# Streaming the expert weights in paired ring slots with row-interleaved layouts, and the matching column order of the token rows and activations

A Trainium2 kernel in raw Bass, reviewed for correctness before it was run.

## The reference

~~~python
import math, functools
import jax, jax.numpy as jnp
from jax import lax
import numpy as np
D_MODEL = 1024
BATCH = 1
SEQ = 256
DEPTH = 1
DEC_BATCH = 8
DEC_SEQ = 1
PAST_LEN = 2048
PAGE_SIZE = 128
RET_HEADS = 4
RET_DK = 128
RET_DV = 256
RET_QK_W = RET_HEADS * RET_DK
RET_V_W = RET_HEADS * RET_DV
RET_CHUNK = 128
ROPE_BASE = 10000.0
GDN_HEADS = 8
GDN_DK = 128
GDN_DV = 128
GDN_QK_W = GDN_HEADS * GDN_DK
GDN_V_W = GDN_HEADS * GDN_DV
GDN_CHUNK = 64
CONV_W = 4
CONV_CH = 2 * GDN_QK_W + GDN_V_W
IN_SPLITS = (RET_QK_W, RET_QK_W, RET_V_W, RET_V_W, CONV_CH, GDN_V_W, GDN_HEADS, GDN_HEADS, D_MODEL, D_MODEL)
IN_WIDTH = sum(IN_SPLITS)
N_EXPERTS = 32
TOP_K = 4
D_FF = D_MODEL
SWIGLU_LIMIT = 7.0
SWIGLU_ALPHA = 1.702
MOE_BLOCK = 128
NORM_EPS = 1e-6
kernel_name = "hybrid_retention_gdn_moe_step"
def rms_normalize(x):
    xf = x.astype(jnp.float32)
    return xf * lax.rsqrt(jnp.mean(xf * xf, axis=-1, keepdims=True) + NORM_EPS)
def rmsnorm(x, w):
    return (rms_normalize(x) * w.astype(jnp.float32)).astype(x.dtype)
def l2norm(x):
    return x * lax.rsqrt(jnp.sum(x * x, axis=-1, keepdims=True) + NORM_EPS)
def rotary(x, pos):
    half = x.shape[-1] // 2
    inv = 1.0 / (ROPE_BASE ** (jnp.arange(half, dtype=jnp.float32) / half))
    ang = pos.astype(jnp.float32)[:, None] * inv[None, :]
    cos = jnp.cos(ang)[None, :, None, :]
    sin = jnp.sin(ang)[None, :, None, :]
    x1, x2 = x[..., :half], x[..., half:]
    return jnp.concatenate([x1 * cos - x2 * sin, x1 * sin + x2 * cos], axis=-1)
def chunk_scan(step, s0, seqs, chunk):
    B, H, L = seqs[0].shape[:3]
    c = chunk if L % chunk == 0 else L
    n = L // c
    xs = tuple(jnp.moveaxis(a.reshape((B, H, n, c) + a.shape[3:]), 2, 0) for a in seqs)
    s, ys = lax.scan(step, s0, xs)
    ys = jnp.moveaxis(ys, 0, 2)
    return s, ys.reshape((B, H, L) + ys.shape[4:])
def retention_step(lg, S, xs):
    q, k, v = xs
    c = q.shape[2]
    idx = jnp.arange(c, dtype=jnp.float32)
    diff = idx[:, None] - idx[None, :]
    causal = diff >= 0
    dmask = jnp.where(causal[None], jnp.exp(jnp.where(causal, diff, 0.0)[None] * lg[:, None, None]), 0.0)
    inner = jnp.einsum('bhid,bhjd->bhij', q, k) * dmask[None]
    q_dec = q * jnp.exp((idx + 1.0)[None, :] * lg[:, None])[None, :, :, None]
    o = jnp.einsum('bhij,bhje->bhie', inner, v) + jnp.einsum('bhid,bhde->bhie', q_dec, S)
    k_dec = k * jnp.exp((c - 1.0 - idx)[None, :] * lg[:, None])[None, :, :, None]
    S_new = S * jnp.exp(c * lg)[None, :, None, None] + jnp.einsum('bhjd,bhje->bhde', k_dec, v)
    return S_new, o
def gdn_step(S, xs):
    q, k, v, g, beta = xs
    c = q.shape[2]
    G = jnp.cumsum(g, axis=-1)
    diff = G[..., :, None] - G[..., None, :]
    lower = jnp.tril(jnp.ones((c, c), dtype=bool))
    strict = jnp.tril(jnp.ones((c, c), dtype=bool), -1)
    decay = jnp.exp(jnp.where(lower, diff, -jnp.inf))
    kb = k * beta[..., None]
    A = jnp.einsum('bhid,bhjd->bhij', kb, k) * jnp.where(strict, decay, 0.0)
    eye = jnp.eye(c, dtype=jnp.float32)
    rhs = jnp.concatenate([v * beta[..., None], kb * jnp.exp(G)[..., None]], axis=-1)
    sol = lax.linalg.triangular_solve(A + eye, rhs, left_side=True, lower=True, unit_diagonal=True)
    u, w = sol[..., :GDN_DV], sol[..., GDN_DV:]
    v_new = u - jnp.einsum('bhik,bhkv->bhiv', w, S)
    attn = jnp.einsum('bhik,bhjk->bhij', q, k) * decay
    o = jnp.einsum('bhik,bhkv->bhiv', q * jnp.exp(G)[..., None], S) + jnp.einsum('bhij,bhjv->bhiv', attn, v_new)
    G_last = G[..., -1:]
    S_new = S * jnp.exp(G_last)[..., None] + jnp.einsum('bhik,bhiv->bhkv', k * jnp.exp(G_last - G)[..., None], v_new)
    return S_new, o
def token_mixer(h, pos, s_ret, s_gdn, s_conv, w_in, conv_w, a_log, dt_bias, gdn_norm_w,
                w_branch_a, w_branch_b, w_out):
    B, L, _ = h.shape
    dt = h.dtype
    f32 = jnp.float32
    p = h @ w_in
    split_idx = np.cumsum(IN_SPLITS)[:-1].tolist()
    q_r, k_r, v_r, g_r, qkv_g, z_g, a_g, b_g, gate_a, gate_b = jnp.split(p, split_idx, axis=-1)
    tr = lambda a: jnp.swapaxes(a, 1, 2)
    lg = jnp.log1p(-jnp.exp2(-5.0 - jnp.arange(RET_HEADS, dtype=f32)))
    q = rotary(q_r.reshape(B, L, RET_HEADS, RET_DK).astype(f32), pos)
    k = rotary(k_r.reshape(B, L, RET_HEADS, RET_DK).astype(f32), pos) * (RET_DK ** -0.5)
    v = v_r.reshape(B, L, RET_HEADS, RET_DV).astype(f32)
    s_ret_new, o = chunk_scan(functools.partial(retention_step, lg), s_ret.astype(f32),
                              (tr(q), tr(k), tr(v)), RET_CHUNK)
    o = rms_normalize(tr(o)).reshape(B, L, RET_V_W)
    o_ret = (o * jax.nn.silu(g_r.astype(f32))).astype(dt)
    xc = jnp.concatenate([s_conv.astype(dt), qkv_g], axis=1)
    acc = xc[:, 0:L].astype(f32) * conv_w[0].astype(f32)
    for i in range(1, CONV_W):
        acc = acc + xc[:, i:i + L].astype(f32) * conv_w[i].astype(f32)
    s_conv_new = xc[:, L:]
    u = jax.nn.silu(acc)
    qg, kg, vg = jnp.split(u, [GDN_QK_W, 2 * GDN_QK_W], axis=-1)
    qg = l2norm(qg.reshape(B, L, GDN_HEADS, GDN_DK)) * (GDN_DK ** -0.5)
    kg = l2norm(kg.reshape(B, L, GDN_HEADS, GDN_DK))
    vg = vg.reshape(B, L, GDN_HEADS, GDN_DV)
    g = -jnp.exp(a_log.astype(f32)) * jax.nn.softplus(a_g.astype(f32) + dt_bias.astype(f32))
    beta = jax.nn.sigmoid(b_g.astype(f32))
    s_gdn_new, og = chunk_scan(gdn_step, s_gdn.astype(f32),
                               (tr(qg), tr(kg), tr(vg), tr(g), tr(beta)), GDN_CHUNK)
    og = rms_normalize(tr(og)) * gdn_norm_w.astype(f32)
    og = og * jax.nn.silu(z_g.astype(f32).reshape(B, L, GDN_HEADS, GDN_DV))
    o_gdn = og.reshape(B, L, GDN_V_W).astype(dt)
    ya = o_ret @ w_branch_a
    yb = o_gdn @ w_branch_b
    m = jax.nn.sigmoid(gate_a) * ya + jax.nn.sigmoid(gate_b) * yb
    return m @ w_out, s_ret_new, s_gdn_new, s_conv_new
def moe_ffn(h, w_router, b_router, w_gate_up, b_gate_up, w_down, b_down):
    B, L, D = h.shape
    T = B * L
    f32 = jnp.float32
    x2 = h.reshape(T, D)
    logits = x2.astype(f32) @ w_router.astype(f32) + b_router.astype(f32)
    top_v, top_i = lax.top_k(logits, TOP_K)
    gate = jax.nn.softmax(top_v, axis=-1)
    n = T * TOP_K
    flat_e = top_i.reshape(n).astype(jnp.int32)
    flat_w = gate.reshape(n)
    flat_t = jnp.arange(n, dtype=jnp.int32) // TOP_K
    order = jnp.argsort(flat_e)
    se = flat_e[order]
    counts = jnp.bincount(flat_e, length=N_EXPERTS)
    start = jnp.cumsum(counts) - counts
    pcounts = (counts + MOE_BLOCK - 1) // MOE_BLOCK * MOE_BLOCK
    pend = jnp.cumsum(pcounts)
    pstart = pend - pcounts
    dest = pstart[se] + (jnp.arange(n, dtype=jnp.int32) - start[se])
    R = (-(-n // MOE_BLOCK) + N_EXPERTS) * MOE_BLOCK
    nb = R // MOE_BLOCK
    rows_t = jnp.full((R,), T, dtype=jnp.int32).at[dest].set(flat_t[order])
    rows_w = jnp.zeros((R,), f32).at[dest].set(flat_w[order])
    block_e = jnp.minimum(jnp.searchsorted(pend, jnp.arange(nb, dtype=jnp.int32) * MOE_BLOCK, side='right'),
                          N_EXPERTS - 1)
    xs = jnp.concatenate([x2, jnp.zeros((1, D), x2.dtype)], axis=0)[rows_t].reshape(nb, MOE_BLOCK, D)
    def expert_block(args):
        xb, e = args
        hb = (xb @ w_gate_up[e] + b_gate_up[e]).astype(f32)
        glu = jnp.minimum(hb[:, :D_FF], SWIGLU_LIMIT)
        lin = jnp.clip(hb[:, D_FF:], -SWIGLU_LIMIT, SWIGLU_LIMIT)
        act = (glu * jax.nn.sigmoid(SWIGLU_ALPHA * glu) * (lin + 1.0)).astype(xb.dtype)
        return act @ w_down[e] + b_down[e]
    ys = lax.map(expert_block, (xs, block_e))
    out = jnp.zeros((T + 1, D), f32).at[rows_t].add(ys.reshape(R, D).astype(f32) * rows_w[:, None])
    return out[:T].reshape(B, L, D).astype(h.dtype)
def decoder_layer(x, pos, s_ret, s_gdn, s_conv, attn_norm_w, w_in, conv_w, a_log, dt_bias, gdn_norm_w,
                  w_branch_a, w_branch_b, w_out, ffn_norm_w, w_router, b_router, w_gate_up, b_gate_up,
                  w_down, b_down):
    mix, sr, sg, sc = token_mixer(rmsnorm(x, attn_norm_w), pos, s_ret, s_gdn, s_conv, w_in, conv_w, a_log,
                                  dt_bias, gdn_norm_w, w_branch_a, w_branch_b, w_out)
    x = x + mix
    x = x + moe_ffn(rmsnorm(x, ffn_norm_w), w_router, b_router, w_gate_up, b_gate_up, w_down, b_down)
    return x, sr, sg, sc
def setup_inputs(seed: int = 0) -> dict:
    key = jax.random.key(seed)
    ks = jax.random.split(key, 24)
    f32 = jnp.float32
    def nrm(k, shape, scale):
        return jax.random.normal(k, shape, f32) * scale
    x_prompt = nrm(ks[0], (BATCH, SEQ, D_MODEL), 1.0)
    x_sample = nrm(ks[1], (DEC_BATCH, DEC_SEQ, D_MODEL), 1.0)
    state_ret = nrm(ks[2], (DEPTH, DEC_BATCH, RET_HEADS, RET_DK, RET_DV), RET_DK ** -0.5)
    state_gdn = nrm(ks[3], (DEPTH, DEC_BATCH, GDN_HEADS, GDN_DK, GDN_DV), GDN_DK ** -0.5)
    state_conv = nrm(ks[4], (DEPTH, DEC_BATCH, CONV_W - 1, CONV_CH), 1.0)
    attn_norm_w = 1.0 + nrm(ks[5], (DEPTH, D_MODEL), 0.02)
    w_in = nrm(ks[6], (DEPTH, D_MODEL, IN_WIDTH), D_MODEL ** -0.5)
    conv_w = nrm(ks[7], (DEPTH, CONV_W, CONV_CH), CONV_W ** -0.5)
    a_log = jnp.log(jax.random.uniform(ks[8], (DEPTH, GDN_HEADS), f32, 1.0, 16.0))
    dtv = jnp.exp(jax.random.uniform(ks[9], (DEPTH, GDN_HEADS), f32, math.log(1e-3), math.log(1e-1)))
    dt_bias = dtv + jnp.log(-jnp.expm1(-dtv))
    gdn_norm_w = 1.0 + nrm(ks[10], (DEPTH, GDN_DV), 0.02)
    w_branch_a = nrm(ks[11], (DEPTH, RET_V_W, D_MODEL), RET_V_W ** -0.5)
    w_branch_b = nrm(ks[12], (DEPTH, GDN_V_W, D_MODEL), GDN_V_W ** -0.5)
    w_out = nrm(ks[13], (DEPTH, D_MODEL, D_MODEL), D_MODEL ** -0.5)
    ffn_norm_w = 1.0 + nrm(ks[14], (DEPTH, D_MODEL), 0.02)
    w_router = nrm(ks[15], (DEPTH, D_MODEL, N_EXPERTS), D_MODEL ** -0.5)
    b_router = nrm(ks[16], (DEPTH, N_EXPERTS), 0.01)
    w_gate_up = nrm(ks[17], (DEPTH, N_EXPERTS, D_MODEL, 2 * D_FF), D_MODEL ** -0.5)
    b_gate_up = nrm(ks[18], (DEPTH, N_EXPERTS, 2 * D_FF), 0.01)
    w_down = nrm(ks[19], (DEPTH, N_EXPERTS, D_FF, D_MODEL), D_FF ** -0.5)
    b_down = nrm(ks[20], (DEPTH, N_EXPERTS, D_MODEL), 0.01)
    final_norm_w = 1.0 + nrm(ks[21], (D_MODEL,), 0.02)
    return {"x_prompt": x_prompt, "x_sample": x_sample, "state_ret": state_ret, "state_gdn": state_gdn,
            "state_conv": state_conv, "attn_norm_w": attn_norm_w, "w_in": w_in, "conv_w": conv_w,
            "a_log": a_log, "dt_bias": dt_bias, "gdn_norm_w": gdn_norm_w, "w_branch_a": w_branch_a,
            "w_branch_b": w_branch_b, "w_out": w_out, "ffn_norm_w": ffn_norm_w, "w_router": w_router,
            "b_router": b_router, "w_gate_up": w_gate_up, "b_gate_up": b_gate_up, "w_down": w_down,
            "b_down": b_down, "final_norm_w": final_norm_w}
def reference(x_prompt, x_sample, state_ret, state_gdn, state_conv, attn_norm_w, w_in, conv_w, a_log, dt_bias,
              gdn_norm_w, w_branch_a, w_branch_b, w_out, ffn_norm_w, w_router, b_router, w_gate_up, b_gate_up,
              w_down, b_down, final_norm_w):
    f32 = jnp.float32
    Bp, Lp = x_prompt.shape[0], x_prompt.shape[1]
    pos_p = jnp.arange(Lp, dtype=jnp.int32)
    pos_s = PAST_LEN + jnp.arange(x_sample.shape[1], dtype=jnp.int32)
    z_ret = jnp.zeros((Bp, RET_HEADS, RET_DK, RET_DV), f32)
    z_gdn = jnp.zeros((Bp, GDN_HEADS, GDN_DK, GDN_DV), f32)
    z_conv = jnp.zeros((Bp, CONV_W - 1, CONV_CH), x_prompt.dtype)
    xp, xs = x_prompt, x_sample
    rp, gp, cp, rs, gs, cs = [], [], [], [], [], []
    for l in range(DEPTH):
        lw = (attn_norm_w[l], w_in[l], conv_w[l], a_log[l], dt_bias[l], gdn_norm_w[l], w_branch_a[l],
              w_branch_b[l], w_out[l], ffn_norm_w[l], w_router[l], b_router[l], w_gate_up[l], b_gate_up[l],
              w_down[l], b_down[l])
        xp, a1, a2, a3 = decoder_layer(xp, pos_p, z_ret, z_gdn, z_conv, *lw)
        xs, b1, b2, b3 = decoder_layer(xs, pos_s, state_ret[l], state_gdn[l], state_conv[l], *lw)
        rp.append(a1); gp.append(a2); cp.append(a3)
        rs.append(b1); gs.append(b2); cs.append(b3)
    y_prompt = rmsnorm(xp, final_norm_w)
    y_sample = rmsnorm(xs, final_norm_w)
    ret_prompt = jnp.stack(rp).astype(state_ret.dtype)
    gdn_prompt = jnp.stack(gp).astype(state_gdn.dtype)
    conv_prompt = jnp.stack(cp).astype(state_conv.dtype)
    ret_sample = jnp.stack(rs).astype(state_ret.dtype)
    gdn_sample = jnp.stack(gs).astype(state_gdn.dtype)
    conv_sample = jnp.stack(cs).astype(state_conv.dtype)
    return (y_prompt, y_sample, ret_prompt, gdn_prompt, conv_prompt, ret_sample, gdn_sample, conv_sample)
_drawn_inputs = setup_inputs
def setup_inputs(seed=0):
    import zlib
    import numpy as np
    out = dict(_drawn_inputs(seed))
    spreads = {}
    factors = {'b_gate_up': 8.0, 'b_down': 8.0, 'final_norm_w': 2.749}
    for name, (base, spread) in spreads.items():
        noise = np.random.default_rng([zlib.crc32(name.encode()), seed]).standard_normal(out[name].shape)
        drawn = base * np.exp(spread * noise) if base else spread * noise
        out[name] = __import__('jax').numpy.asarray(drawn.astype(out[name].dtype))
    for name, factor in factors.items():
        out[name] = (out[name] * factor).astype(out[name].dtype)
    return out
~~~

## The kernel before

This version passed the check below.

Parts that the change does not touch are left out, as marked.

~~~python
from contextlib import ExitStack
import numpy as np
import concourse.bass as bass
from concourse import mybir
ALU = mybir.AluOpType
ACT = mybir.ActivationFunctionType
F32 = mybir.dt.float32
U32 = mybir.dt.uint32
I32 = mybir.dt.int32
AX = mybir.AxisListType
P = 128
D = 1024
KT = D // P
NB, PAST = 8, 2048
TOK = 256 + NB
TILES = [(0, P), (1, P), (2, NB)]
RH, RDV = 4, 256
GH = 8
CCH = 3 * GH
EPS = 1e-6
IN_W = 9232
NF = 32
WCOL = (4096, 4608, 3072, 3584, 5120, 5632, 6144, 6656, 2048, 2560, 0, 512, 1024, 1536, 7184, 7696, 8208, 8720)
BLOCKS = [8 + t if t < 8 else t - 8 if t < 16 else t for t in range(CCH)]
NBASE = 16
PW = 2048
PREG = 73728
AB = 7168
NE, TOPK, SLOTS = 32, 4, 64
NM = -(-TOK // SLOTS)
NEXTRA = (TOK * TOPK - NE) // SLOTS
CHUNKS = [("gate_up", 0, k) for k in range(KT)]
for b in range(1, NE - 1):
    CHUNKS += ([("gate_up", b, k) for k in range(4)] + [("down", b - 1, k) for k in range(2)]
               + [("gate_up", b, k) for k in range(4, 6)] + [("down", b - 1, k) for k in range(2, 4)]
               + [("gate_up", b, k) for k in range(6, 8)])
CHUNKS += [("gate_up", NE - 1, k) for k in range(KT)]
CHUNKS += [("down", b, k) for b in (NE - 2, NE - 1) for k in range(4)]
PLACE = {c: i for i, c in enumerate(CHUNKS)}
RING = 16
LOGG = [float(np.log1p(-np.exp2(np.float32(-5.0 - h)))) for h in range(RH)]
C_ID, C_INC, C_ONE, C_D4 = 0, P, 2 * P, 3 * P
C_SLOT = C_D4 + 32
C_J = C_SLOT + P
C_QV = C_J + NEXTRA
C_NEG = C_QV + NE * (NM - 1)
C_DM = C_NEG + P
C_TRIG = C_DM + RH * P
C_QDT = C_TRIG + 3 * 2 * 2 * 64
C_KD = C_QDT + RH * P
C_DIAG = C_KD + RH
C_GAM = C_DIAG + NB * NB
C_NC = C_GAM + 1
def constants():
    t = np.zeros((P, C_NC), np.float64)
    i = np.arange(P)
    row, col = i[:, None], i[None, :]
    t[:, C_ID:C_ID + P] = row == col
    t[:, C_INC:C_INC + P] = row <= col
# ... lines 60 to 67 left out
    for c, _ in TILES:
        pos = (i + P * c if c < 2 else np.full(P, PAST)).astype(np.float32)
        ang = (pos[:, None] * inv[None, :]).astype(np.float32).astype(np.float64)
        for cs, f in enumerate((np.cos, np.sin)):
# ... lines 72 to 80 left out
def build_layer(nc, d, o):
    with ExitStack() as ctx:
# ... lines 83 to 92 left out
        def sem(name):
            return ctx.enter_context(nc.semaphore(name))
        def bank(i):
            return ctx.enter_context(nc.psum_tensor(f"bank{i}", [P, 512], F32))
        wreg = base[0]
        base[0] += 96 * 1024
        wslot = [at(f"wslot{u}", wreg + 16384 * u, [P, KT, 512]) for u in range(2)]
        scr = wreg + 32768
        xtok = at("xtok", scr, [P, 3, D])
        sqx = at("sqx", scr + 12288, [P, D])
        sqx2 = at("sqx2", scr + 16384, [NB, D])
        dg = at("dg", scr + 20480, [P, 3, P])
        abp = at("abp", scr + 23104, [P, TOK])
        ut0 = wreg + 65536
        uT = at("uT", ut0, [P, CCH, TOK])
        raw = at("raw", ut0 + 25600, [P, 2, 259])
        p0 = base[0]
        Pt = new("Pt", [P, 2, PW])
        ps0 = base[0]
        base[0] = p0 + PREG
        xr0 = base[0]
        XT = new("XT", [P, KT, TOK])
        base[0] = xr0 + 12288
        ht0 = base[0]
        HT = new("HT", [P, KT, TOK])
        k0 = base[0]
        K = new("K", [P, C_NC])
# ... lines 120 to 146 left out
        GT = at("GT", p0 + 67968, [2 * GH, 2, P])
# ... lines 148 to 168 left out
        Sr = at("Sr", ps0, [P, RH, RDV])
        oq = [at(f"oq{c}", p0 + 8192 * c, [P, KT, P]) for c in range(2)]
        rr = [at(f"rr{c}", p0 + 8192 * c, [P, RH, P]) for c in range(2)]
        Ssr = [at(f"Ssr{u}", scr + 8192 * u, [P, 2, RH, RDV]) for u in range(4)]
        TU = at("TU", ps0 + 25088, [P, 2, 2, GH, 64])
# ... lines 174 to 187 left out
        oqd = at("oqd", ut0 + 32032, [P, KT, NB])
        mb = [p0 + 32768]
        def mnew(name, shape, dt=F32):
            n = 4
# ... lines 192 to 194 left out
            mb[0] += -(-n // 32) * 32
            assert mb[0] <= p0 + PREG, mb[0]
            return t
        hrow = mnew("hrow", [P, 3, D])
        Lg, gt, eq, sel, ex = [mnew(n, [P, 3, NE]) for n in ("Lg", "gt", "eq", "sel", "ex")]
        mx = mnew("mx", [P, 3, 8])
        red = mnew("red", [P, 3])
        Z = mnew("Z", [P, 3, NE])
        R0 = mnew("R0", [P, 3, NE])
        R = mnew("R", [P, 3, NM * NE])
        cnt = mnew("cnt", [1, NE])
        NX = NE * (NM - 1)
# ... lines 207 to 209 left out
        O = mnew("O", [P, 3, SLOTS])
        Ow = mnew("Ow", [P, 3, P])
        ct0 = mb[0]
        CT = mnew("CT", [P, 2 * P + 32])
        xw0 = mb[0]
        xg, glu, lin, xT = [mnew(n, [P, 512]) for n in ("xg", "glu", "lin", "xT")]
        mb[0] += 256
        XwT = at("XwT", xw0, [P, KT, TOK])
        sqt = at("sqt", p0 + 32768, [P, 2, TOK])
        lgc = at("lgc", ct0, [64, TOK])
        bgb = mnew("bgb", [P, 2, 512])
        XC = 4
        xcmp, xtmp = [at(n, xr0 + 2048 * i, [1, XC, NX]) for i, n in enumerate(("xcmp", "xtmp"))]
        WN = at("WN", xr0, [P, D])
        wr, br = at("wr", xr0 + 8448, [P, KT, NE]), at("br", xr0 + 9472, [P, NE])
        X = at("X", ht0, [P, 2, D])
        Xd, WNd, hd = [at(n, wn0 + 1024 * i, [P, 256]) for i, n in enumerate(("Xd", "WNd", "hd"))]
        bd = mnew("bd", [P, 512])
        bgu, ZT = at("bgu", xr0 + 4096, [1, 2, 2, 512]), at("ZT", ed0, [P, 2 * P + 32])
        sg, ac, acT, yb = [at(n, k0 + 4 * C_NEG + 2048 * i, [P, 512]) for i, n in enumerate(("sg", "ac", "acT", "yb"))]
        ring = [at(f"ring{k}", (wreg + 65536 + 8192 * k, wreg + 32768 + 8192 * (k - 4), p0 + 8192 * (k - 8),
                                wreg + 8192 * (k - 12))[k // 4], [P, 2 * D]) for k in range(RING)]
        B = [bank(i) for i in range(8)]
        gates_out = nc.dram_tensor("gates_out", (2, 2, GH, P), F32, kind="Internal").ap()
        base_in = nc.dram_tensor("base_in", (2 * GH, KT, NBASE, NBASE), F32, kind="Internal").ap()
        base_TU = nc.dram_tensor("base_TU", (2, 2 * GH, KT, NBASE, NBASE), F32, kind="Internal").ap()
        ident = K[:, C_ID:C_ID + P]
        ones = K[:, C_ONE:C_ONE + P]
        diag = K[:, C_DIAG:C_GAM].rearrange("p (b m) -> p b m", b=NB)
        def quad(b, n=P):
            return b[:, 0:4 * n].rearrange("p (j n) -> p j n", j=4)
        def bc(ap, n, axis=2):
            a = ap.unsqueeze(axis)
            shape = list(a.shape)
            shape[axis] = n
            return a.broadcast_to(shape)
        def half_rows(f):
            return f.rearrange("p (a n) -> p a n", a=2)
        def half(f, i):
            return f[:, 4 * i:4 * i + 4, :]
        inc = K[:, C_INC:C_INC + P]
        Tc, Uc = TU[:, 0], TU[:, 1]
        class Order:
# ... lines 253 to 257 left out
            def did(self, ins, name):
                assert self.names[self.n] == name, (self.names[self.n], name)
                self.n += 1
                ins.then_inc(self.s, 1)
            def wait(self, eng, name):
                eng.wait_ge(self.s, self.value(name))
        s_const, s_sums, s_wn, s_tables = sem("s_const"), sem("s_sums"), sem("s_wn"), sem("s_tables")
        s_x = [sem(f"s_x{c}") for c in range(3)]
# ... lines 266 to 287 left out
        MM = Order(sem("gdn_products"), ["G", "GT", "egb"] + [f"l2k{q}" for q in range(4)]
# ... lines 289 to 293 left out
        DV = Order(sem("gdn_dve"), ["GB", "kd", "D.0", "D.1", "dB.0", "dB.1"] + [f"nk{q}" for q in range(4)]
# ... lines 295 to 298 left out
        AC = Order(sem("gdn_act"), ["GT", "egb", "eG", "eGl", "eGb", "kds", "exp.0", "exp.1", "sqk"]
# ... lines 300 to 303 left out
        PL = Order(sem("gdn_pool"), ["z", "zf", "qe", "sqd"])
        RP = Order(sem("ret_products"), ["rT0", "rT1", "rT2", "rT3", "qT", "in0", "in1", "dS0", "o0", "o1", "dS1",
                                         "n0", "n1"] + [x for s in range(4) for x in (f"qS{s}", f"out{s}")]
                   + ["o4T", "nd"])
        RD = Order(sem("ret_dve"), ["inT0", "inT1", "qd", "oT0", "oT1", "S1", "z6", "g0", "g1", "S.0", "S.1", "S.2",
                                    "S.3", "o4", "gd"])
        RA = Order(sem("ret_act"), ["rT0", "rT1", "rT2", "rT3", "qT", "Sr", "sq0", "sq1", "rl0", "rl1", "rr0",
                                    "rr1", "od", "oqd", "rld", "rrd"])
        MS = Order(sem("gds_products"), ["n0.0", "n1.0", "k", "v", "n0.1", "n1.1", "kS", "qk", "o4T", "out0", "nd", "out1",
                                         "out2", "out3"])
        DS = Order(sem("gds_dve"), ["egd0", "egd", "z", "k4", "v4", "N.0", "N.1", "vn1", "vn", "o4", "S0", "S1", "zd", "S2", "S3"])
        AS = Order(sem("gds_act"), ["eg"] + [f"{x}{i}.{c}" for c in range(2) for x in ("ln", "rt") for i in range(2)]
                   + ["od", "oqd", "lnd", "rrd"])
        PS = Order(sem("gds_pool"), ["qmg", "kmg", "qkp", "vm0", "vm1"])
        s_bw = [sem(f"s_bw{u}") for u in range(2)]
        s_bt, s_mul, s_ob, s_wr = sem("s_bt"), sem("s_mul"), sem("s_ob"), sem("s_wr")
        s_mix, s_xw, s_sqt, s_lgc, s_lt, s_rt = [sem(n) for n in ("s_mix", "s_xw", "s_sqt", "s_lgc", "s_lt", "s_rt")]
        s_hr, s_hrev, s_xa, s_xaev = sem("s_hr"), sem("s_hrev"), sem("s_xa"), sem("s_xaev")
        s_fss, s_frs, s_h, s_fsum, s_xz, s_fw = [sem(n) for n in ("s_fss", "s_frs", "s_h", "s_fsum", "s_xz", "s_fw")]
        s_lg, s_ex, s_exd, s_sel, s_pos, s_tab, s_ext, s_bdn = [sem(n) for n in (
            "s_lg", "s_ex", "s_exd", "s_sel", "s_pos", "s_tab", "s_ext", "s_bdn")]
        s_last, m_bh, m_end, s_bb = [sem(n) for n in ("s_last", "m_bh", "m_end", "s_bb")]
        s_zg, s_zt, s_ztev = sem("s_zg"), sem("s_zt"), sem("s_ztev")
        m_w = [sem(f"m_w{k}") for k in range(RING)]
        m_use = sem("m_use")
        (m_bgu, m_bb, m_O, m_Ow, m_gx, m_gxev, m_tx, m_txev, m_b1, m_b2, m_glu, m_lin, m_lin2, m_sig,
         m_act, m_ta, m_taev, m_yev, m_tc, m_tcev, m_cb, m_acc) = [sem(n) for n in (
             "m_bgu", "m_bb", "m_O", "m_Ow", "m_gx", "m_gxev", "m_tx", "m_txev", "m_b1", "m_b2",
             "m_glu", "m_lin", "m_lin2", "m_sig", "m_act", "m_ta", "m_taev", "m_yev", "m_tc", "m_tcev", "m_cb", "m_acc")]
        s_fin = sem("s_fin")
        def after(eng, s, per, b, plus=0):
            if isinstance(b, int) and b * per + plus <= 0:
                return
            eng.wait_ge(s, b * per + plus)
        def arrived(eng, kind, b, k):
            if isinstance(b, int):
                i = PLACE[kind, b, k]
                eng.wait_ge(m_w[i % RING], 16 * (i // RING + 1))
                return ring[i % RING]
            i = k if kind == "gate_up" else KT + k
            after(eng, m_w[i], 16, b, 16 * (NE * 12 // RING + 1 - NE))
            return ring[i]
        def used(eng, kind, b):
            if isinstance(b, int):
                if b >= 0:
                    eng.wait_ge(m_use, PLACE[kind, b, KT - 1 if kind == "gate_up" else 3] + 1)
                return
            after(eng, m_use, 12, b, KT if kind == "gate_up" else 12)
        def extra_blocks(eng, body, many=None):
            if many is None:
                eng.wait_ge(s_ext, 2)
                many = eng.value_load(xni[0:1, 0:1], min_val=0, max_val=NEXTRA)
            with eng.If(many > 0):
                with eng.Fori(0, NEXTRA) as j:
                    with eng.If(j < many):
                        body(j, j + NE)
        def chain(eng, s):
            n = [0]
            def link(ins):
                n[0] += 1
                ins.then_inc(s, 1)
                eng.wait_ge(s, n[0])
            return link
        block = ctx.enter_context(nc.Block())
        w_in = d["w_in"][0].rearrange("(k p) n -> p k n", p=P)
        @block.sync
        def _(sp):
            for c in (0, 2, 1):
                if c < 2:
                    sp.dma_start(xtok[:, c, :], d["x_prompt"][0][P * c:P * c + P, :]).then_inc(s_x[c], 16)
                else:
                    sp.dma_start(xtok[0:NB, 2, :], d["x_sample"].rearrange("b l n -> (b l) n")).then_inc(s_x[2], 16)
            sp.dma_start(wslot[0][:, :, 0:256], w_in[:, :, WCOL[0]:WCOL[0] + 256]).then_inc(s_w0, 16)
# ... lines 377 to 397 left out
            for b in range(KT):
                rows = slice(NBASE * b, NBASE * b + NBASE)
                sp.dma_start(base_in[:, b].rearrange("c j i -> j c i"), At[rows, :, :, rows].rearrange(
                    "p c h i -> p (c h) i")).then_inc(s_e, 16)
            sp.wait_ge(s_e, 128)
            sp.dma_start(E[:, :, :], base_in.rearrange("c b j i -> (c b) j i")).then_inc(s_e, 16)
            PL.wait(sp, "z")
            for a in range(4):
                rows, first = slice(32 * a, 32 * a + NBASE), 32 * (a % 2) + NBASE
                sp.dma_start(Al[rows, :, :, first:first + NBASE].rearrange("p c h i -> p (c h) i"),
                             At[rows, :, :, 32 * a + NBASE:32 * a + 32].rearrange("p c h i -> p (c h) i")
                             ).then_inc(s_al, 16)
            sp.wait_ge(s_ct, 20)
# ... lines 411 to 415 left out
            for b in range(KT):
                rows, first = slice(NBASE * b, NBASE * b + NBASE), NBASE * (b % 4)
                sp.dma_start(TU[rows, :, :, :, first:first + NBASE].rearrange("p t c h i -> p (t c h) i"),
                             base_TU[:, :, b].rearrange("t c j i -> j (t c) i")).then_inc(s_tu, 16)
            sp.wait_ge(s_ct, 24)
# ... lines 421 to 454 left out
            RD.wait(sp, "S1")
            sp.dma_start(o[2][0, 0].rearrange("h k v -> k h v"), Sr[:, :, :]).then_inc(s_retout, 16)
            sp.wait_ge(s_fm, 24)
            load_w(17)
            for s in range(4):
                RD.wait(sp, f"S.{s}")
                sp.dma_start(o[5][0, 2 * s:2 * s + 2].rearrange("b h k v -> k (b h) v"),
                             Ssr[s][:, :, :, :].rearrange("p b h v -> p (b h) v")).then_inc(s_retout, 16)
            for r in range(5):
                if r < 2:
                    sp.wait_ge(s_fm, 28 + 4 * r)
                else:
                    sp.wait_ge(s_bt, 4 * r - 4)
                load_branch(r)
            def expert(table, e):
                if isinstance(e, int):
                    return table[0][e]
                return table[0][bass.ds(e, 1)].rearrange("a n m -> (a n) m")
            def load_chunk(kind, e, k, slot):
                if kind == "gate_up":
                    sp.dma_start(ring[slot][:, :], expert(d["w_gate_up"], e)[P * k:P * k + P, :]).then_inc(m_w[slot], 16)
                else:
                    sp.dma_start(half_rows(ring[slot][:, :]), expert(d["w_down"], e)[2 * P * k:2 * P * k + 2 * P, :].rearrange(
                        "(a p) n -> p a n", p=P)).then_inc(m_w[slot], 16)
            def load_bias(b, e):
                after(sp, m_bb, 1, b, -1)
                sp.dma_start(bgu[:, :, :, :], d["b_gate_up"][0][bass.ds(e, 1), :].rearrange(
                    "o (t g n) -> o g t n", t=2, g=2)).then_inc(m_bgu, 16)
            def load_next(first, last):
                for i in range(first, last):
                    kind, b, k = CHUNKS[i]
                    if i >= RING:
                        sp.wait_ge(m_use, i - RING + 1)
                    load_chunk(kind, b, k, i % RING)
            load_next(0, 4)
            sp.wait_ge(s_bt, 16)
            load_branch(5)
            sp.wait_ge(s_retout, 80)
            load_next(4, 12)
            sp.wait_ge(s_mix, 8)
            for j in range(4):
                sp.dma_start(bd[NE * j:NE * j + NE, :], d["b_down"][0][:, 512 * (j % 2):512 * (j % 2) + 512]).then_inc(s_bdn, 16)
            sp.wait_ge(s_bt, 20)
            load_next(12, 14)
            sp.wait_ge(s_bt, 24)
            load_next(14, 16)
            load_next(RING, len(CHUNKS))
            sp.wait_ge(s_ext, 2)
            fw = d["final_norm_w"].rearrange("(a n) -> a n", a=1)
            sp.dma_start(WN[:, :], fw.broadcast_to([P, D])).then_inc(s_wn, 16)
            for j in range(4):
                sp.dma_start(WNd[32 * j:32 * j + 32, :], fw[:, 256 * j:256 * j + 256].broadcast_to([32, 256])).then_inc(s_wn, 16)
            def extra(j, b):
                e = sp.value_load(xei[0:1, bass.ds(j, 1)], min_val=0, max_val=NE - 1)
                after(sp, m_use, 12, b)
                for k in range(KT):
                    load_chunk("gate_up", e, k, k)
                load_bias(b, e)
                for k in range(4):
                    load_chunk("down", e, k, KT + k)
            extra_blocks(sp, extra)
            sp.wait_ge(s_h, 1)
            sp.dma_start(o[0][0][P:2 * P, :], hrow[:, 1, :]).then_inc(s_fin, 16)
            sp.wait_ge(s_frs, 3)
            sp.dma_start(o[0][0][0:P, :], hrow[:, 0, :]).then_inc(s_fin, 16)
            ys = o[1].rearrange("b l n -> (b l) n")
            sp.wait_ge(s_h, 2)
            for j in range(4):
                sp.dma_start(ys[:, 256 * j:256 * j + 256], hd[32 * j:32 * j + NB, :]).then_inc(s_fin, 16)
            sp.wait_ge(s_fin, 96)
            sp.wait_ge(s_gdnout, 16)
            sp.wait_ge(s_retout, 80)
        @block.tensor
        def _(pe):
            pe.wait_ge(s_const, 16)
            for c in (0, 2, 1):
                r = TILES[c][1]
                pe.wait_ge(s_x[c], 16)
                for k in range(KT):
                    if c < 2:
                        f = 256 * (k % 2) + P * c
                        t = pe.transpose(B[2 + k // 2][:, f:f + P], xtok[:, c, P * k:P * k + P], ident)
                    else:
                        t = pe.transpose(B[6][:, NB * k:NB * k + NB], xtok[0:NB, 2, P * k:P * k + P],
                                         K[0:NB, C_ID:C_ID + NB])
                    if c == 1 and k % 2 or c == 2 and k == KT - 1:
                        t.then_inc(s_tr, 1)
            pe.wait_ge(s_cwr, 48)
# ... lines 543 to 567 left out
            def prod(lhsT, rhs):
                return lambda out, h: pe.matmul(out, lhsT(h), rhs(h), start=True, stop=True)
            def conv(first, last):
                for t in range(first, last):
                    u, m = t // 4 % 2, t % 4
                    if t == 0:
                        pe.wait_ge(s_w0, 16)
                    elif t == 2:
                        pe.wait_ge(s_w[0], 16)
                    elif m == 0:
                        pe.wait_ge(s_w[u], 16 * (t // 8 + 1))
                    pe.wait_ge(s_raw, t + 1)
# ... lines 580 to 585 left out
            def feature(n):
                u, m = n // 4 % 2, n % 4
                if m == 0:
                    pe.wait_ge(s_w[u], 16 * (n // 8 + (4 if n < 16 else 6)))
                if n >= 2:
                    pe.wait_ge(s_fev, n - 1)
# ... lines 592 to 594 left out
                t.then_inc(s_fm, 1)
            def features(first, last):
                for n in range(first, last):
                    feature(n)
# ... lines 599 to 664 left out
            def blocks(name, bank, product, sides):
# ... lines 666 to 668 left out
                MM.did(t, name)
            def out_of(bank, rows, h, cols=slice(0, 64)):
                return bank[rows, 64 * h + cols.start:64 * h + cols.stop]
            def sixteens(lhsT, rhs):
# ... lines 673 to 705 left out
            for c in range(2):
                DV.wait(pe, f"T5.{c}")
                blocks(f"Y6.{c}", B[6 + c], lambda bank, q, h: pe.matmul(
                    out_of(bank, end, h), At[top, c, h, end], Tc[top, c, h, :], start=True, stop=True), (0,))
            def turned(name, c, banks, first):
                heads(lambda i: f"{name}{i}.{c}", banks,
                      lambda out, h: pe.transpose(out, uT[:, first + h, P * c:P * c + P], ident))
# ... lines 713 to 822 left out
            features(15, 16)
            def decoding_tokens(lhsT, w, sbank, done):
                for k in range(KT):
                    for g in range(4):
                        t = pe.matmul(sbank[32 * g:32 * g + NB, 0:P], lhsT[:, k, 2 * P:TOK],
                                      w[:, k, P * g:P * g + P], start=(k == 0), stop=(k == KT - 1))
                t.then_inc(done, 1)
            def prompt_tokens(lhsT, w, banks, done):
                for c in range(2):
                    for k in range(KT):
                        t = pe.matmul(banks[c][:, :], lhsT[:, k, P * c:P * c + P], w[:, k, :],
                                      start=(k == 0), stop=(k == KT - 1))
                    t.then_inc(done, 1)
            def by_tokens(lhsT, w, banks, sbank, done):
                prompt_tokens(lhsT, w, banks, done)
                decoding_tokens(lhsT, w, sbank, done)
# ... lines 839 to 900 left out
            def decode_state(s):
# ... lines 902 to 911 left out
                RP.did(t, f"qS{s}")
                RD.wait(pe, f"S.{s - 1}" if s else "S1")
                for bb in range(2):
                    for h in range(RH):
# ... lines 916 to 977 left out
            hbanks = [B[3], B[4], B[5], B[6], B[7], B[0]]
            def to_tokens(c, g, src, bank, done):
                r = TILES[c][1]
                for j in range(4):
                    t = pe.transpose(bank[0:r, P * j:P * j + P], src[:, 4 * g + j, P * c:P * c + r], ident)
                t.then_inc(done, 1)
            def normed_rows(n):
                pe.wait_ge(s_ob, 7)
# ... lines 986 to 1040 left out
            def block_of(f, k):
                first = P * (k % 4) + 64 * (k // 4)
                return f[:, first:first + 64]
            def gate_up(b, ks=range(KT)):
                if ks[0] == 0:
                    after(pe, m_txev, 1, b, 1)
                    after(pe, m_b2, 1, b)
                for k in ks:
                    w = arrived(pe, "gate_up", b, k)
                    for part in range(2):
                        for g in range(2):
                            t = pe.matmul(B[part][64 * g:64 * g + 64, :], block_of(xT, k),
                                          w[:, D * part + 512 * g:D * part + 512 * g + 512],
                                          start=(k == 0), stop=(k == KT - 1))
                    t.then_inc(m_use, 1)
            def turn_act(b):
                after(pe, m_act, 1, b, 1)
# ... lines 1058 to 1060 left out
                t.then_inc(m_ta, 1)
            def down(b, ks=range(4), home=B[2]):
                if ks[0] == 0:
                    after(pe, m_taev, 1, b, 1)
# ... lines 1065 to 1069 left out
                for k in ks:
                    w = arrived(pe, "down", b, k)
                    for a in range(2):
                        for g in range(2):
                            t = pe.matmul(home[64 * g:64 * g + 64, :], block_of(acT, 2 * k + a),
                                          w[:, D * a + 512 * g:D * a + 512 * g + 512],
                                          start=(k == 0 and a == 0), stop=(k == 3 and a == 1))
                    t.then_inc(m_use, 1)
            def turn_c(b):
                after(pe, m_Ow, 1, b, 1)
# ... lines 1080 to 1184 left out
        def _(act):
# ... lines 1186 to 1202 left out
            for j in (2, 3):
                act.wait_ge(s_tr, j + 2)
                nc.scalar.copy(XT[:, 2 * j:2 * j + 2, 0:2 * P], B[2 + j][:, :].rearrange("p (k t) -> p k t", k=2)
                               ).then_inc(s_xt, 1)
            def raw_out(first, last):
                for t in range(first, last):
                    act.wait_ge(s_ct, t + 1)
# ... lines 1210 to 1223 left out
            nc.scalar.activation(beta[:, :, :], gts[:, :, GH:2 * GH], ACT.Sigmoid).then_inc(s_ga, 1)
            def silu(first, done):
                act.wait_ge(s_cv, done + 2)
                f = uT[:, first:first + GH, 0:2 * P]
                nc.scalar.activation(f, f, ACT.Silu).then_inc(s_silu, 1)
            def squares(first, done, name):
                act.wait_ge(s_silu, done)
                AC.did(nc.scalar.activation(sq[:, first:first + GH, :], uT[:, first:first + GH, 0:2 * P], ACT.Square), name)
            def logs(q, bank, first, name):
# ... lines 1233 to 1282 left out
            t.then_inc(s_eTev, 1)
            def features(first, last):
                for n in range(first, last):
                    act.wait_ge(s_fm, n + 1)
                    nc.scalar.activation((zT, gT, gaT, gbT)[n // KT][:, n % KT, :], B[n % 2][:, 0:TOK],
                                         ACT.Silu if n < 2 * KT else ACT.Sigmoid).then_inc(s_fev, 1)
            DV.wait(act, "nk3")
            features(0, 2)
# ... lines 1291 to 1367 left out
            for n in range(4):
# ... lines 1369 to 1372 left out
                for g in range(4):
                    h, f = (2 * u + g // 2, RDV + P * (g % 2)) if n >= 2 else (g, P * u)
                    t = nc.scalar.copy(dq[32 * h:32 * h + NB, f:f + P], B[6 + u][32 * g:32 * g + NB, 0:P])
                t.then_inc(s_pfA, 1)
# ... lines 1377 to 1419 left out
            nc.scalar.preload_act_table_set("sqrt_and_others")
            for m in range(KT):
                act.wait_ge(s_ob, m + 1)
                after(act, s_lg, 1, m - 1)
                nc.scalar.activation(sqt[:, m % 2, :], XT[:, m, :], ACT.Square).then_inc(s_sqt, 1)
            act.wait_ge(s_lg, KT)
            nc.scalar.copy(lgc[:, :], B[2][0:64, 0:TOK]).then_inc(s_lgc, 1)
            act.wait_ge(s_lt, 1)
            for first, last, r in ((0, 2, P), (2, 3, NB)):
                sums = B[1][0:r, 0:192].rearrange("p (c n) -> p c n", c=3)[:, first:last, 32:33]
                nc.scalar.activation(rs[0:r, first:last].unsqueeze(2), sums, ACT.Sqrt, bias=eps[0:r, :], scale=1.0 / D
                                     ).then_inc(s_rs, 1)
            parts = [(c, g) for c in range(3) for g in range(2)]
            hbanks = [B[3], B[4], B[5], B[6], B[7], B[0]]
            act.wait_ge(s_rt, 1)
            for n, (c, g) in enumerate(parts):
                r = TILES[c][1]
                act.wait_ge(s_hr, n + 1)
                nc.scalar.activation(hrow[0:r, c, 512 * g:512 * g + 512], hbanks[n][0:r, :], ACT.Copy,
                                     scale=rs[0:r, c:c + 1]).then_inc(s_hrev, 1)
            for n in range(4):
                c, g = parts[n]
                act.wait_ge(s_xa, n + 1)
                nc.scalar.copy(X[:, c, 512 * g:512 * g + 512], hbanks[n][:, :]).then_inc(s_xaev, 1)
            act.wait_ge(s_exd, 1)
            nc.scalar.activation(ex[:, :, :], ex[:, :, :], ACT.Exp).then_inc(s_ex, 1)
            def rows_out(b):
                after(act, m_gx, 1, b, 1)
                after(act, m_tx, 1, b)
                nc.scalar.copy(xg[:, :], B[3][:, :]).then_inc(m_gxev, 1)
            def x_out(b):
                after(act, m_tx, 1, b, 1)
                used(act, "gate_up", b - 1)
                nc.scalar.copy(xT[:, :], B[4][:, :]).then_inc(m_txev, 1)
            def sigmoid(b):
                after(act, m_glu, 1, b, 1)
                after(act, m_act, 1, b)
                nc.scalar.activation(sg[:, :], glu[:, :], ACT.Sigmoid, scale=1.702).then_inc(m_sig, 1)
            def act_out(b):
                after(act, m_ta, 1, b, 1)
                used(act, "down", b - 1)
                nc.scalar.copy(acT[:, :], B[5][:, :]).then_inc(m_taev, 1)
            def c_out(b):
# ... lines 1463 to 1465 left out
            def y_out(b, home=B[2]):
                used(act, "down", b)
                after(act, m_cb, 3, b, 3)
                nc.scalar.copy(yb[:, :], home[:, :]).then_inc(m_yev, 1)
# ... lines 1470 to 1477 left out
            for j in range(4):
                rows = slice(32 * j, 32 * j + NB)
                t = nc.scalar.copy(Xd[rows, :], B[7][rows, 0:256])
            t.then_inc(s_xaev, 1)
            act.wait_ge(s_hr, 6)
# ... lines 1483 to 1513 left out
            for c in range(2):
                nc.scalar.activation(hrow[:, c, :], X[:, c, :], ACT.Square, accum_out=ss[:, c:c + 1]).then_inc(s_fss, 1)
            nc.scalar.activation(hd[:, :], Xd[:, :], ACT.Square, accum_out=ss[:, 2:3]).then_inc(s_fss, 1)
            act.wait_ge(s_fss, 2)
# ... lines 1518 to 1520 left out
            act.wait_ge(s_fw, 3)
            nc.scalar.activation(hrow[:, 0, :], X[:, 0, :], ACT.Copy, scale=rs[:, 0:1]).then_inc(s_frs, 1)
        @block.gpsimd
        def _(pool):
# ... lines 1525 to 1592 left out
        def _(dve):
# ... lines 1594 to 1623 left out
            for k in range(KT):
                if k >= 4:
                    dve.wait_ge(s_xt, k // 2 - 1)
                v.scalar_tensor_tensor(HT[:, k, :], XT[:, k, :], nw[:, 0, k:k + 1], B[1][:, 0:TOK], ALU.mult, ALU.mult
                                       ).then_inc(s_ht, 1)
            def taps(first, last):
                for t in range(first, last):
                    dve.wait_ge(s_raw, t + 3)
# ... lines 1632 to 1634 left out
                    for j in range(1, 4):
                        dve.wait_ge(s_cvc, 3 * t + j)
                        v.scalar_tensor_tensor(acc, raw[:, t % 2, j:j + 256], cw[:, blk, j:j + 1], acc, ALU.mult, ALU.add
                                               ).then_inc(s_cvc if j < 3 else s_cv, 1)
            def l2norm(q, first, name):
                AC.wait(dve, f"r{name}{q}")
# ... lines 1641 to 2033 left out
            def scalar_of(table, r, c, i):
                if isinstance(i, int):
                    return table[0:r, c, i:i + 1]
                return table[0:r, c:c + 1, bass.ds(i, 1)].rearrange("p a n -> p (a n)")
# ... lines 2038 to 2049 left out
            def activate(b):
                used(dve, "gate_up", b)
                if isinstance(b, int) and b == 0:
                    dve.wait_ge(s_bb, 32)
                after(dve, m_bb, 1, b)
                after(dve, m_act, 1, b)
                v.tensor_tensor(glu[:, :], B[0][:, :], bgb[:, 0, :], ALU.add).then_inc(m_b1, 1)
                v.tensor_tensor(lin[:, :], B[1][:, :], bgb[:, 1, :], ALU.add).then_inc(m_b2, 1)
                after(dve, m_b1, 1, b, 1)
                v.tensor_scalar(glu[:, :], glu[:, :], 7.0, None, ALU.min).then_inc(m_glu, 1)
                after(dve, m_b2, 1, b, 1)
                v.tensor_scalar(lin[:, :], lin[:, :], 7.0, -7.0, ALU.min, ALU.max).then_inc(m_lin, 1)
                after(dve, m_lin, 1, b, 1)
                after(dve, m_glu, 1, b, 1)
                v.scalar_tensor_tensor(lin[:, :], lin[:, :], 1.0, glu[:, :], ALU.add, ALU.mult).then_inc(m_lin2, 1)
                after(dve, m_lin2, 1, b, 1)
                after(dve, m_sig, 1, b, 1)
                after(dve, m_ta, 1, b)
                v.tensor_tensor(ac[:, :], lin[:, :], sg[:, :], ALU.mult).then_inc(m_act, 1)
            homes = ((B[6], B[7]), (B[2], B[3]))
            def accumulate(n):
                for c in range(2):
                    after(dve, m_cb, 3, n, c + 1)
                    after(dve, m_acc, 3, n)
                    for g in range(2):
                        f = X[:, c, 512 * g:512 * g + 512]
                        t = v.tensor_tensor(f, f, homes[c][g][:, :], ALU.add)
                    t.then_inc(m_acc, 1)
                after(dve, m_cb, 3, n, 3)
                v.tensor_tensor(Xd[:, :], Xd[:, :], B[4][:, 0:256], ALU.add).then_inc(m_acc, 1)
            onehot(1, 1)
            activate(0)
            dve.wait_ge(s_xaev, 5)
            for b in range(1, NE):
                accumulate(b - 1)
                if b + 1 < NE:
                    onehot(b + 1, b + 1)
# ... lines 2087 to 2112 left out
            dve.wait_ge(s_fw, 3)
            v.tensor_scalar(hrow[:, 1, :], X[:, 1, :], rs[:, 1:2], None, ALU.mult).then_inc(s_h, 1)
            dve.wait_ge(s_frs, 2)
            link(v.reciprocal(rs[:, 2:3], rs[:, 2:3]))
            v.scalar_tensor_tensor(hd[:, :], Xd[:, :], rs[:, 2:3], WNd[:, :], ALU.mult, ALU.mult).then_inc(s_h, 1)
_INS = ["x_prompt", "x_sample", "state_ret", "state_gdn", "state_conv", "attn_norm_w", "w_in", "conv_w", "a_log",
        "dt_bias", "gdn_norm_w", "w_branch_a", "w_branch_b", "w_out", "ffn_norm_w", "w_router", "b_router",
        "w_gate_up", "b_gate_up", "w_down", "b_down", "final_norm_w"]
_OUTS = [(1, 256, 1024), (8, 1, 1024), (1, 1, 4, 128, 256), (1, 1, 8, 128, 128), (1, 1, 3, 3072),
         (1, 8, 4, 128, 256), (1, 8, 8, 128, 128), (1, 8, 3, 3072)]
def kernel(**inputs):
# ... lines 2124 to 2127 left out
    for name in _INS + ["consts"]:
        a = np.ascontiguousarray(constants() if name == "consts" else inputs[name])
        arrays[f"in_{name}"] = a
        d[name] = nc.dram_tensor(f"in_{name}", a.shape, mybir.dt.from_np(a.dtype), kind="ExternalInput").ap()
    for i, shape in enumerate(_OUTS):
        outs.append(nc.dram_tensor(f"out_{i}", shape, F32, kind="ExternalOutput").ap())
# ... lines 2134 to 2137 left out
~~~

## The change

The expert weight stream moves from sixteen transfers of 8 KiB per partition to eight double slots of 16 KiB per partition, so that each partition reads one long contiguous run of DRAM and there are half as many DMAs. Each partition therefore holds 2 adjacent rows of `w_gate_up` or 4 adjacent rows of `w_down`. The contraction order is matched by permuting the normed rows as they leave PSUM and the activation product as it is written. The last four `down` chunks stay single, each with its own completion, so that the tail of the stream does not wait for a whole pair.

~~~diff
--- before.py
+++ after.py
@@ -37,8 +37,10 @@
 CHUNKS += [("gate_up", NE - 1, k) for k in range(KT)]
 CHUNKS += [("down", b, k) for b in (NE - 2, NE - 1) for k in range(4)]
 PLACE = {c: i for i, c in enumerate(CHUNKS)}
 RING = 16
+PAIRS = RING // 2
+SINGLE = PLACE["down", NE - 1, 0]
 LOGG = [float(np.log1p(-np.exp2(np.float32(-5.0 - h)))) for h in range(RH)]
 C_ID, C_INC, C_ONE, C_D4 = 0, P, 2 * P, 3 * P
 C_SLOT = C_D4 + 32
 C_J = C_SLOT + P
@@ -226,10 +228,11 @@
         Xd, WNd, hd = [at(n, wn0 + 1024 * i, [P, 256]) for i, n in enumerate(("Xd", "WNd", "hd"))]
         bd = mnew("bd", [P, 512])
         bgu, ZT = at("bgu", xr0 + 4096, [1, 2, 2, 512]), at("ZT", ed0, [P, 2 * P + 32])
         sg, ac, acT, yb = [at(n, k0 + 4 * C_NEG + 2048 * i, [P, 512]) for i, n in enumerate(("sg", "ac", "acT", "yb"))]
-        ring = [at(f"ring{k}", (wreg + 65536 + 8192 * k, wreg + 32768 + 8192 * (k - 4), p0 + 8192 * (k - 8),
-                                wreg + 8192 * (k - 12))[k // 4], [P, 2 * D]) for k in range(RING)]
+        pair = [at(f"pair{k}", (wreg + 65536 + 16384 * k, wreg + 32768 + 16384 * (k - 2), p0 + 16384 * (k - 4),
+                                wreg + 16384 * (k - 6))[k // 2], [P, 4 * D]) for k in range(PAIRS)]
+        ring = [pair[k // 2][:, 2 * D * (k % 2):2 * D * (k % 2) + 2 * D] for k in range(RING)]
         B = [bank(i) for i in range(8)]
         gates_out = nc.dram_tensor("gates_out", (2, 2, GH, P), F32, kind="Internal").ap()
         base_in = nc.dram_tensor("base_in", (2 * GH, KT, NBASE, NBASE), F32, kind="Internal").ap()
         base_TU = nc.dram_tensor("base_TU", (2, 2 * GH, KT, NBASE, NBASE), F32, kind="Internal").ap()
@@ -323,9 +326,10 @@
         s_lg, s_ex, s_exd, s_sel, s_pos, s_tab, s_ext, s_bdn = [sem(n) for n in (
             "s_lg", "s_ex", "s_exd", "s_sel", "s_pos", "s_tab", "s_ext", "s_bdn")]
         s_last, m_bh, m_end, s_bb = [sem(n) for n in ("s_last", "m_bh", "m_end", "s_bb")]
         s_zg, s_zt, s_ztev = sem("s_zg"), sem("s_zt"), sem("s_ztev")
-        m_w = [sem(f"m_w{k}") for k in range(RING)]
+        m_w = [sem(f"m_w{k}") for k in range(PAIRS)]
+        m_w2 = [sem(f"m_second{k}") for k in range(2)]
         m_use = sem("m_use")
         (m_bgu, m_bb, m_O, m_Ow, m_gx, m_gxev, m_tx, m_txev, m_b1, m_b2, m_glu, m_lin, m_lin2, m_sig,
          m_act, m_ta, m_taev, m_yev, m_tc, m_tcev, m_cb, m_acc) = [sem(n) for n in (
              "m_bgu", "m_bb", "m_O", "m_Ow", "m_gx", "m_gxev", "m_tx", "m_txev", "m_b1", "m_b2",
@@ -337,13 +341,19 @@
             eng.wait_ge(s, b * per + plus)
         def arrived(eng, kind, b, k):
             if isinstance(b, int):
                 i = PLACE[kind, b, k]
-                eng.wait_ge(m_w[i % RING], 16 * (i // RING + 1))
+                if i % 2 == 0:
+                    eng.wait_ge(m_w[i // 2 % PAIRS], 16 * (i // RING + 1))
+                elif i > SINGLE:
+                    eng.wait_ge(m_w2[(i - SINGLE) // 2], 16)
                 return ring[i % RING]
             i = k if kind == "gate_up" else KT + k
-            after(eng, m_w[i], 16, b, 16 * (NE * 12 // RING + 1 - NE))
+            if i % 2 == 0:
+                after(eng, m_w[i // 2], 16, b, 16 * (NE * 12 // RING + 1 - NE))
             return ring[i]
+        def by_rows(f, a):
+            return f.rearrange("p (i n a) -> p i n a", a=a, n=P), lambda f: f.rearrange("p (i a n) -> p i n a", a=a, n=P)
         def used(eng, kind, b):
             if isinstance(b, int):
                 if b >= 0:
                     eng.wait_ge(m_use, PLACE[kind, b, KT - 1 if kind == "gate_up" else 3] + 1)
@@ -469,24 +479,30 @@
             def expert(table, e):
                 if isinstance(e, int):
                     return table[0][e]
                 return table[0][bass.ds(e, 1)].rearrange("a n m -> (a n) m")
-            def load_chunk(kind, e, k, slot):
-                if kind == "gate_up":
-                    sp.dma_start(ring[slot][:, :], expert(d["w_gate_up"], e)[P * k:P * k + P, :]).then_inc(m_w[slot], 16)
-                else:
-                    sp.dma_start(half_rows(ring[slot][:, :]), expert(d["w_down"], e)[2 * P * k:2 * P * k + 2 * P, :].rearrange(
-                        "(a p) n -> p a n", p=P)).then_inc(m_w[slot], 16)
+            def load_pair(kind, e, k, slot):
+                rows, a = (2 * P, 2) if kind == "gate_up" else (4 * P, 4)
+                sp.dma_start(pair[slot][:, :], expert(d["w_" + kind], e)[rows * k:rows * k + rows, :].rearrange(
+                    "(p a) n -> p (a n)", a=a)).then_inc(m_w[slot], 16)
+            def load_single(i):
+                kind, e, k = CHUNKS[i]
+                done = m_w2[(i - SINGLE) // 2] if i % 2 else m_w[i // 2 % PAIRS]
+                sp.dma_start(ring[i % RING][:, :], d["w_down"][0][e][2 * P * k:2 * P * k + 2 * P, :].rearrange(
+                    "(p a) n -> p (a n)", a=2)).then_inc(done, 16)
             def load_bias(b, e):
                 after(sp, m_bb, 1, b, -1)
                 sp.dma_start(bgu[:, :, :, :], d["b_gate_up"][0][bass.ds(e, 1), :].rearrange(
                     "o (t g n) -> o g t n", t=2, g=2)).then_inc(m_bgu, 16)
             def load_next(first, last):
-                for i in range(first, last):
+                for i in range(first, min(last, SINGLE), 2):
                     kind, b, k = CHUNKS[i]
                     if i >= RING:
-                        sp.wait_ge(m_use, i - RING + 1)
-                    load_chunk(kind, b, k, i % RING)
+                        sp.wait_ge(m_use, i - RING + 2)
+                    load_pair(kind, b, k // 2, i // 2 % PAIRS)
+                for i in range(SINGLE, last):
+                    sp.wait_ge(m_use, i - RING + 1)
+                    load_single(i)
             load_next(0, 4)
             sp.wait_ge(s_bt, 16)
             load_branch(5)
             sp.wait_ge(s_retout, 80)
@@ -506,13 +522,13 @@
                 sp.dma_start(WNd[32 * j:32 * j + 32, :], fw[:, 256 * j:256 * j + 256].broadcast_to([32, 256])).then_inc(s_wn, 16)
             def extra(j, b):
                 e = sp.value_load(xei[0:1, bass.ds(j, 1)], min_val=0, max_val=NE - 1)
                 after(sp, m_use, 12, b)
-                for k in range(KT):
-                    load_chunk("gate_up", e, k, k)
+                for k in range(4):
+                    load_pair("gate_up", e, k, k)
                 load_bias(b, e)
-                for k in range(4):
-                    load_chunk("down", e, k, KT + k)
+                for k in range(2):
+                    load_pair("down", e, k, 4 + k)
             extra_blocks(sp, extra)
             sp.wait_ge(s_h, 1)
             sp.dma_start(o[0][0][P:2 * P, :], hrow[:, 1, :]).then_inc(s_fin, 16)
             sp.wait_ge(s_frs, 3)
@@ -1434,9 +1450,10 @@
             act.wait_ge(s_rt, 1)
             for n, (c, g) in enumerate(parts):
                 r = TILES[c][1]
                 act.wait_ge(s_hr, n + 1)
-                nc.scalar.activation(hrow[0:r, c, 512 * g:512 * g + 512], hbanks[n][0:r, :], ACT.Copy,
+                rows, turned = by_rows(hbanks[n][0:r, :], 2)
+                nc.scalar.activation(turned(hrow[0:r, c, 512 * g:512 * g + 512]), rows, ACT.Copy,
                                      scale=rs[0:r, c:c + 1]).then_inc(s_hrev, 1)
             for n in range(4):
                 c, g = parts[n]
                 act.wait_ge(s_xa, n + 1)
@@ -2064,9 +2081,11 @@
                 v.scalar_tensor_tensor(lin[:, :], lin[:, :], 1.0, glu[:, :], ALU.add, ALU.mult).then_inc(m_lin2, 1)
                 after(dve, m_lin2, 1, b, 1)
                 after(dve, m_sig, 1, b, 1)
                 after(dve, m_ta, 1, b)
-                v.tensor_tensor(ac[:, :], lin[:, :], sg[:, :], ALU.mult).then_inc(m_act, 1)
+                a = 2 if isinstance(b, int) and b == NE - 1 else 4
+                rows, turned = by_rows(lin[:, :], a)
+                v.tensor_tensor(turned(ac[:, :]), rows, by_rows(sg[:, :], a)[0], ALU.mult).then_inc(m_act, 1)
             homes = ((B[6], B[7]), (B[2], B[3]))
             def accumulate(n):
                 for c in range(2):
                     after(dve, m_cb, 3, n, c + 1)
~~~

## The check

The check is the build for the chip, then a run in the instruction-level simulator with its race detector on. The run must end, and the outputs must be finite and agree with the reference within bounds. The ways it can end:

A. it passes
B. a data race: two accesses to the same memory (SBUF, PSUM or DRAM) that nothing orders, a PSUM bank conflict among them
C. a semaphore race: a wait that different increments can meet, or an increment or clear that is not ordered with a wait and can change what the wait sees
D. deadlock or hang: instructions wait on each other for ever, whether the build finds the cycle, the simulator stops, or the run times out
E. NaN or inf turns up in an output or on the way
F. wrong values: finite, but they differ from the reference by more than the check allows
G. a read of memory that was never written or still holds another tile's data, or an access out of bounds
H. the build refuses the kernel: no space, an operand or instruction that the hardware rules do not allow, or a check of the builder such as low-precision accumulation
I. the chip stops the program with an error

## The review, before the run

**Contraction order, gate_up.** `load_pair` with a=2 puts rows 256k+2p and 256k+2p+1 on partition p, so ring chunk k holds row 256(k//2)+2p+k%2. The `hrow` write sends source column 256i+2n+a to position 256i+128a+n. Chunk k=2i+a of `xT` therefore has feature 256i+2n+a on partition n, which matches. The permutation stays inside 256 columns, so the halves 512g are intact. All 512 columns are written for all six parts. The visible router path uses `XT`, `sqt` and `lgc`, not `hrow`.

**Contraction order, down.** A pair has a=4: partition p holds rows 512k+4p+a. Ring chunk k and inner a give feature chunk c=2k+a with row 512(c//4)+4p+c%4. `ac` is written at 128a+n from column 4n+a, so block j of half g holds feature 512g+4n+j, and `block_of` maps c=4g+j to it. These match.

For the last expert `load_single` holds rows 256k+2p+a. With a=2, block j=2i+a of half g holds 512g+256i+2n+a, so c=2(2g+i)+a, which also matches. Only `b == NE - 1` takes a=2. Block 30 is loaded in pairs (376, 378), and the extra blocks have a non-integer b, use `load_pair` and get a=4. Biases are added before the permuted write or on output columns, so they are unaffected.

**Pairing.** `CHUNKS` has 8+30·12+8+8=384 entries, every run has even length, and each pair starts on an even k. `SINGLE`=380 is even. Pairs cover 0..379 and singles cover 380..383. Every segment boundary (4, 12, 14, 16) is even.

**Arrival counts.** `m_w[6]` gets 23 pairs (12..364) and then single 380. The wait is 16·(380//16+1)=384=16·24. `m_w[7]` works the same way for 382. Chunks 381 and 383 use `m_w2[0]` and `m_w2[1]` at 16, and the loader picks the same semaphores. Other odd chunks need no wait, because the same in-order engine has already waited for the even half. In the extras the wait is 16(j+25), after exactly 24 increments on each of `m_w[0..5]`. Gate_up uses pairs 0..3 and down uses 4 and 5 on both sides.

**Reuse.** A pair overwrites chunks i-16 and i-15. `sp.wait_ge(m_use, i - RING + 2)` covers both, and a single waits for its own slot only. A second DMA on a semaphore is issued only after the tensor engine has passed the wait for the first, so no two DMAs in flight share a count. The stricter wait needs chunk i-15 consumed, which depends only on chunks already issued, so there is no cycle.

**Addresses.** `pair[k//2]` plus 8192·(k%2) gives the old address of every slot in all four regions. The start-up segments load the same bytes after the same waits. Pairs 4 and 5 end at p0+32768, where `hrow` begins.

**Shapes and operands.** DMA sides are 128×4096 for pairs and 128×2048 for singles. The DRAM merge `(a n)` is contiguous. The engine patterns have three free dimensions; the Trainium skill's page on DVE scalar operands and state names the tensor-tensor layout as three 3-D patterns, and partitions are separate (SBUF page). Both DVE inputs start at partition 0. Ten weight semaphores replace sixteen.

**Numerics.** Only the fp32 summation order changes. No accumulation group or PSUM bank changes.

**Least trust.** The `hrow` permutation deserves the least trust: an elided reader that expects natural column order would give finite wrong values. The later visible uses overwrite `hrow` before reading it as output. The next doubt is the elided tensor-engine tail, but the old `m_use` counts already required it to follow `CHUNKS`.

A 0.91, B 0.02, C 0.01, D 0.01, E 0.00, F 0.03, G 0.005, H 0.015, I 0.00

Forecast: A.

## The result

The version passed the check. It also gave the right result on a Trainium2 chip.

## An earlier try

An earlier version of this change read memory that it had not written, or went out of bounds:

~~~text
RuntimeError: Attempt to read data for sbuf tensor ring0_194 (id: 151) accessed memory that's potentially conflicting with
  - pair0_210 (line 87, 
~~~

From that version to this one:

~~~diff
--- before.py
+++ after.py
@@ -223,22 +223,21 @@
         XC = 4
         xcmp, xtmp = [at(n, xr0 + 2048 * i, [1, XC, NX]) for i, n in enumerate(("xcmp", "xtmp"))]
         WN = at("WN", xr0, [P, D])
         wr, br = at("wr", xr0 + 8448, [P, KT, NE]), at("br", xr0 + 9472, [P, NE])
         X = at("X", ht0, [P, 2, D])
         Xd, WNd, hd = [at(n, wn0 + 1024 * i, [P, 256]) for i, n in enumerate(("Xd", "WNd", "hd"))]
         bd = mnew("bd", [P, 512])
         bgu, ZT = at("bgu", xr0 + 4096, [1, 2, 2, 512]), at("ZT", ed0, [P, 2 * P + 32])
         sg, ac, acT, yb = [at(n, k0 + 4 * C_NEG + 2048 * i, [P, 512]) for i, n in enumerate(("sg", "ac", "acT", "yb"))]
-        ring = [at(f"ring{k}", (wreg + 65536 + 8192 * k, wreg + 32768 + 8192 * (k - 4), p0 + 8192 * (k - 8),
-                                wreg + 8192 * (k - 12))[k // 4], [P, 2 * D]) for k in range(RING)]
         pair = [at(f"pair{k}", (wreg + 65536 + 16384 * k, wreg + 32768 + 16384 * (k - 2), p0 + 16384 * (k - 4),
                                 wreg + 16384 * (k - 6))[k // 2], [P, 4 * D]) for k in range(PAIRS)]
+        ring = [pair[k // 2][:, 2 * D * (k % 2):2 * D * (k % 2) + 2 * D] for k in range(RING)]
         B = [bank(i) for i in range(8)]
         gates_out = nc.dram_tensor("gates_out", (2, 2, GH, P), F32, kind="Internal").ap()
         base_in = nc.dram_tensor("base_in", (2 * GH, KT, NBASE, NBASE), F32, kind="Internal").ap()
         base_TU = nc.dram_tensor("base_TU", (2, 2 * GH, KT, NBASE, NBASE), F32, kind="Internal").ap()
         ident = K[:, C_ID:C_ID + P]
         ones = K[:, C_ONE:C_ONE + P]
         diag = K[:, C_DIAG:C_GAM].rearrange("p (b m) -> p b m", b=NB)
         def quad(b, n=P):
             return b[:, 0:4 * n].rearrange("p (j n) -> p j n", j=4)
~~~

## Why

The change rests on four things: a ring that is read through the tensor that was written, a contraction order that is the same on both matmul operands, completion counts that fit a mix of pairs and singles, and a reuse wait that covers both chunks that a pair overwrites.

**The ring's owner.** The earlier try decides this one. It made `ring0` to `ring15` with `at(...)` at the same addresses as the pairs. Loads of pairs went into `pair`, matmuls read `ring`, and the tool stopped it: "Attempt to read data for sbuf tensor ring0_194 (id: 151) accessed memory that's potentially conflicting with - pair0_210". The addresses were equal, so the data would have been in the right place. The refusal was about which tensor owned the bytes.

The version that passed has `ring = [pair[k // 2][:, 2 * D * (k % 2):2 * D * (k % 2) + 2 * D] for k in range(RING)]`. Loads of pairs, loads of singles and matmul reads now all name the same tensor. The diff between the two versions changes nothing else.

**Contraction order.** A matmul sums over partitions and chunks, so any row order is right if both operands use it. `"(p a) n -> p (a n)"` with a=2 puts row 256i+2p+a on partition p of chunk 2i+a. The `turned` write of `hrow` puts column 256i+2n+a at 256i+128a+n, which is the same feature. For `w_down` pairs a=4, and `ac` is permuted with a=4. Permuting only one side would have given finite wrong sums.

The last expert is the easy slip. Its four `down` chunks come through `load_single` with `a=2`, so `a = 2 if isinstance(b, int) and b == NE - 1 else 4` must name exactly that block. Leaving `a` at 4 would have spoiled expert 31 alone. Neither slip was run.

**Arrival.** `CHUNKS` has 8+360+8+8 = 384 entries and `SINGLE` is 380. `m_w[6]` receives 23 pair loads (12, 28, ..., 364) and then single 380. The wait is 16·(380//16+1) = 384 = 16·24. An odd chunk of a pair needs no wait, because the tensor engine has waited for its even partner just before.

For singles that argument ends, since 381 is a separate DMA from 380. `m_w2` gives it its own count. Sharing `m_w[6]` instead would have let one DMA's increments stand in for the other's, a hazard that the Trainium skill's page "DMA: Bandwidth & Descriptors" describes for two DMAs in flight on one semaphore. That slip was not run.

**Reuse.** The pair at chunk i overwrites chunks i-16 and i-15. Both are consumed once `m_use` reaches i-14, which is `sp.wait_ge(m_use, i - RING + 2)`. The old `+ 1` would have let the second half land while chunk i-15 could still be read. This too was not run.

**Not settled.** The extra blocks run only under `eng.If(many > 0)`, and nothing shown says whether any expert had more than `SLOTS` tokens. Their waits fit on paper: 24 loads on each of `m_w[0]` to `m_w[5]`, then a target of 16·(j+25). The speed gain is not shown either.

## On a chip

A chip run was made and gave the right result, so the main path is confirmed there for the run shown. It does not show how the DMAs behave under other timings, where the code relies on at most one load in flight per weight semaphore, nor whether the longer runs made the stream faster; nothing shown measures that.

## The review in hindsight

The forecast was right. The step that decided it was tracing row and feature indices through both operands, with the exception for the last expert worked out separately, together with the counts on `m_w[6]` and the `m_w2` semaphores. The pass bears those out for the main path.

There is one gap. The paragraph on addresses says, rightly, that `pair[k//2]` plus an offset "gives the old address of every slot in all four regions", but it does not ask which tensor owns the bytes. The same equality held in the earlier try, which was refused on its read of `ring0`. What closes the suspicion is that `ring` is a slice of `pair`, so that reader and writer share one tensor. That line was in the diff, and the review used it only for arithmetic.

The extra blocks were counted correctly, but the review did not say that their running depends on the routing.

## What to carry to other kernels

When a buffer is regrouped into larger slots, make the small slots views of the large tensor: a read through a second tensor at the same address, of bytes loaded through the first, was refused by the simulator even though the bytes coincided. When a load interleaves rows, write the row index of both matmul operands as a formula, and do so again for every block that is loaded by another routine. When one DMA replaces two, recount the completion waits and widen the reuse wait to the last chunk it overwrites; where transfers stay separate, give each one in flight its own semaphore, as the skill's DMA page advises.
